# A change to a kernel

A Trainium2 kernel in raw Bass for eight cores. Each change is traced through the code before it is run; then its result is given, and at the end why.

## The inputs

From the reference program:

~~~python
D_MODEL = 1024
BATCH = 1
SEQ = 16384
DEPTH = 1
DEC_BATCH = 2
DEC_SEQ = 8192
PAST_LEN = 128
N_GROUPS = 3
WINDOWS = (128, 512, 2048)
DILATIONS = (1, 4, 16)
HEADS_PER_GROUP = 8
HEAD_DIM = 64
ATTN_WIDTH = HEADS_PER_GROUP * HEAD_DIM
QKV_WIDTH = N_GROUPS * ATTN_WIDTH
CONV_WIDTH = 512
CONV_K = 3
N_BRANCH = 2
IN_WIDTH = 3 * QKV_WIDTH + ATTN_WIDTH + 4 * CONV_WIDTH + N_BRANCH * D_MODEL
RMS_EPS = 1e-6
NEG_BIG = -1e30
kernel_name = "hybrid_dilated_attn_shortconv_encoder"
def setup_inputs(seed: int = 0) -> dict:
    key = jax.random.key(seed)
    ks = jax.random.split(key, 10)
    f32 = jnp.float32
    x_prompt = jax.random.normal(ks[0], (BATCH, SEQ, D_MODEL), f32)
    x_sample = jax.random.normal(ks[1], (DEC_BATCH, DEC_SEQ, D_MODEL), f32)
    norm_g = 1.0 + 0.02 * jax.random.normal(ks[2], (DEPTH, D_MODEL), f32)
    w_in = jax.random.normal(ks[3], (DEPTH, D_MODEL, IN_WIDTH), f32) * D_MODEL ** -0.5
    b_gate = 0.01 * jax.random.normal(ks[4], (DEPTH, N_BRANCH * D_MODEL), f32)
    conv_w = jax.random.normal(ks[5], (DEPTH, CONV_K, CONV_WIDTH), f32) * CONV_K ** -0.5
    w_attn_out = jax.random.normal(ks[6], (DEPTH, ATTN_WIDTH, D_MODEL), f32) * ATTN_WIDTH ** -0.5
    w_conv_out = jax.random.normal(ks[7], (DEPTH, CONV_WIDTH, D_MODEL), f32) * CONV_WIDTH ** -0.5
    w_o = jax.random.normal(ks[8], (DEPTH, D_MODEL, D_MODEL), f32) * D_MODEL ** -0.5
    final_g = 1.0 + 0.02 * jax.random.normal(ks[9], (D_MODEL,), f32)
    return {"x_prompt": x_prompt, "x_sample": x_sample, "norm_g": norm_g, "w_in": w_in,
            "b_gate": b_gate, "conv_w": conv_w, "w_attn_out": w_attn_out,
            "w_conv_out": w_conv_out, "w_o": w_o, "final_g": final_g}
~~~

## The kernel

This version passes the check below. Parts that the changes do not touch are left out, as marked.

~~~python
import contextlib
import dataclasses
import typing
import numpy as np
import ml_dtypes
import concourse.bass as bass
import concourse.mybir as mybir
from concourse.bass_utils import run_bass_kernel_spmd
F32 = mybir.dt.float32
BF16 = mybir.dt.bfloat16
AF = mybir.ActivationFunctionType
ALU = mybir.AluOpType
# ... lines 13 to 17 left out
NOWN = 2048
WIN = 4096
XROWS = 6144
NI = XROWS // 16
EPS = 1e-6
DIL = (1, 4, 16)
VB_T = 192
# ... lines 25 to 28 left out
UNITS = [(0, 0), (0, 1), (0, 2)] + [(hp, g) for hp in (1, 2, 3) for g in (2, 0, 1)]
FIRST_CONV = (1, 0)
# ... lines 31 to 47 left out
        for t, base in enumerate((-64, 64)):
# ... lines 49 to 64 left out
    def __init__(self, sem, by=1):
        self.sem, self.by, self.n = sem, by, 0
        self.now, self.last = {}, None
    def up(self, *keys):
        self.n += self.by
        for k in keys:
            assert k not in self.now, k
            self.now[k] = self.n
        return self.sem, self.by
    def at(self, *key):
        if self.last is None:
            return self.sem, 0
        return self.sem, self.last[key]
    def counted(self):
        self.last, self.now, self.n = self.now, {}, 0
# ... lines 80 to 88 left out
    def ap(self, col, dims, p0=0, npart=128):
        key = (col, tuple(map(tuple, dims)), p0, npart)
        if key not in self.memo:
            self.memo[key] = bass.AP(self.t, self.off + p0 * self.ps + col, [[self.ps, npart]] + [list(d) for d in dims])
        return self.memo[key]
    def cols(self, c0, n, p0=0, npart=128):
        return self.ap(c0, [[1, n]], p0, npart)
# ... lines 96 to 122 left out
def build_program():
# ... lines 124 to 134 left out
    with contextlib.ExitStack() as es:
        def sb(name, shape, dt):
            return es.enter_context(nc.sbuf_tensor(name, shape, dt))
        def signal(name, by=1):
            return Signal(es.enter_context(nc.semaphore(name)), by)
        YB = 119 * 1024
        hnT_t = sb("hnT", [128, 8 * WIN], BF16)
        wbf_t = sb("wbf", [128, 8 * 1024], BF16)
        et_t = sb("et", [128, 2 * 1536], BF16)
        Y_t = sb("Y", [128, YB // 2], BF16)
        cf_t = sb("cf", [128, 64], F32)
        stat_t = sb("stat", [128, 32], F32)
# ... lines 147 to 150 left out
        ps_t = es.enter_context(nc.psum_tensor("ps", [128, 4096], F32))
        hnT, wbf, etv, cf, stat = (Buf(t[:]) for t in (hnT_t, wbf_t, et_t, cf_t, stat_t))
        cbf, patt, ex, ue = (Buf(t[:]) for t in (cbf_t, patt_t, ex_t, ue_t))
        ident = cbf.cols(384, 128)
        def yb(kb, nbytes, dt):
            lo = int(kb * 1024)
            assert lo % 32 == 0 and lo + nbytes <= YB, (kb, nbytes)
            a = Y_t[:, lo // 2:(lo + nbytes) // 2]
            return Buf(a.bitcast(F32) if dt == F32 else a)
        bankv = [Buf(ps_t[:, 512 * b:512 * (b + 1)]) for b in range(8)]
        bankb = [Buf(ps_t[:, 512 * b:512 * (b + 1)].bitcast(BF16)) for b in range(8)]
        bank2 = [Buf(ps_t[:, 512 * b:512 * (b + 2)]) for b in range(7)]
        gattn = yb(0, 16384, BF16)
        gconv = yb(16, 16384, BF16)
# ... lines 165 to 168 left out
        accV = yb(80, 16384, F32)
# ... lines 170 to 182 stand in the diff
        woV = yb(72, 16384, BF16)
# ... lines 184 to 186 left out
        XN = {k: yb(k, 2048, BF16) for k in (24, 26, 30, 80, 82, 84, 86)}
        jk0, jk1, jk3 = yb(28, 2048, BF16), yb(116, 2048, BF16), yb(20, 2048, BF16)
        fgV = [yb(112, 4096, F32), yb(16, 4096, F32)]
        xt3 = [(104, 108, 0, 4, 8, 12, 16, 64, 68), (104, 0, 4, 8, 12, 24, 28)]
        grow, one, idle = yb(96, 4096, F32), yb(100, 512, F32), yb(100.5, 1024, BF16)
        g_in, ones = grow.cols(0, 1024, 0, 1), one.cols(0, 128, 0, 1)
        filled, fence = signal("bank_filled"), signal("first_row_tiles_done")
        act_freed, dve_freed = signal("bank_freed_by_act"), signal("bank_freed_by_dve")
        act_made, dve_made, pool_made = signal("made_by_act"), signal("made_by_dve"), signal("made_by_pool")
        w_in = [signal("weights_in%d" % i, 16) for i in range(8)]
        x_in = {k: signal("x_in%d" % k, 16) for k in XT}
        y_out = [{k: signal("y_out%d_%d" % (h, k), 16) for k in xt3[h]} for h in range(2)]
# ... lines 199 to 202 left out
        vt_turned, carried = signal("values_turned", 16), signal("edges_carried", 16)
        kept = [signal("edges_kept%d" % i, 16) for i in range(2)]
        gb1_in, wo_in = signal("norm_vector_again_in", 16), signal("output_weights_in", 16)
# ... lines 206 to 231 left out
        def unit_group(h, u):
            return 24 * h + u + (h == 0 and u > 0)
# ... lines 234 to 263 left out
        def step(kind, **k):
            steps.append(Step(kind, **k))
            return steps[-1]
        def bank(by, among=None):
            b = among if isinstance(among, int) else min(among or ring["r"], key=lambda x: (ring["at"][x], x))
            ring["i"] += 1
            ring["at"][b] = ring["i"]
            turn_of[b] += 1
            freer[b, turn_of[b]] = by
            return b, turn_of[b]
        def wload(k, js=None, behind=None):
            js = [j for j in (range(4) if js is None else js) if k < 48 and j < len(blocks[k])]
            for j in js:
                s = place(k, j)
                loads_of_place[s] += 1
                load_of[k, j] = (s, loads_of_place[s])
                step("wload", name=(s, loads_of_place[s]), c=blocks[k][j] // 128, x=behind)
        used = set()
        def weights(k, js, banks):
            out = []
            for j in js:
                s, n = load_of[k, j]
                out.append((s, n, (s, n) not in used))
                used.add((s, n))
                last_of_load[s, n] = banks[-1]
            return tuple(out)
        def proj(name, k, j, parts, copies, by="act", among=None, **kw):
# ... lines 291 to 426 left out
        tiles = []
        used_xt, used_xn = {}, {}
        def tile(loads, places, xt, xn, by="dve"):
# ... lines 430 to 438 left out
        own_tiles = [tile([(R16[p] * NI + 64, [(1, 128)], 0, 128)], [(p * 256 + 64, [[1, 128]], 0, [[1, 128]])],
                          XT0[p % 7], XN0[p % 3], "act" if p in (4, 8, 11) else "dve") for p in range(16)]
        near = [span(j, (48, 192), 16, (12, 20, 4, 8)[j], XN0[(16 + j) % 3], "act") for j in range(4)]
        beside = tile([((own0(1) + 128), [(1, 1)], 0, 1)], [], 12, XN0[20 % 3])
        XT0H = (20, 4, 8, 12, 104, 108)
        far = [span(c, i0s, n, XT0H[i % 6], XN0[(21 + i) % 3], "act" if i % 2 else "dve") for i, (c, i0s, n) in enumerate(
            (c, i0s, n) for c in range(4) for i0s, n in (((0,), 32), ((32, 208), 16), ((224,), 32)))]
# ... lines 446 to 455 left out
        def normed(t, kind="norm"):
            step(kind, x=t)
            if t.i in next_in and next_in[t.i].i < 21:
                step("load", x=next_in[t.i])
# ... lines 460 to 485 stand in the diff
        QKV = {"v": (2, vtV, 64, "act"), "k": (1, ktV[0], 64, "dve"), "q": (0, qtV[0], 0, "act")}
        qkv_bank = {}
        def qkv_block(what, p):
            j, buf, c0, by = QKV[what]
            c, x = p // 4, p % 4
            if x == 0:
                qkv_bank[what] = bank(by)
            by_blocks((what, 0, 0, c), 0, j, c, qkv_bank[what],
                      lambda bv: [(buf.ap(c0 + 16 * c, [[4, 4], [64, 32], [1, 4]]), bv.ap(*I4))], by=by, only=(x,))
# ... lines 495 to 500 left out
        step("warm", c=4)
# ... lines 502 to 529 stand in the diff
        def conv_blocks(c, between):
            bs = [conv_bank(j) for j in range(4)]
# ... lines 532 to 547 stand in the diff
            qkv_block("v", 4 + x)
# ... lines 549 to 554 left out
        def own_qkv(what, c):
            j, buf, c0, by = QKV[what]
# ... lines 557 to 603 stand in the diff
        late_fin = []
        def attention_block(h, u, c, last=None):
# ... lines 606 to 617 left out
        def fin_gate(h, k, hp, cc, th):
            bs = (bank("dve"),)
            w = weights(k, (3,), bs)
            step("gate", h=h, hp=hp, c=cc, banks=bs, weights=w, x=th, products=lambda banks: [
# ... lines 622 to 632 stand in the diff
            pending.setdefault((h, u), []).extend(steps[a:])
        pending[0, 0] = [s for s in steps if s.kind in ("proj", "values_turn") and s.ends]
# ... lines 635 to 640 stand in the diff
                k2 = unit_group(h, u + 2) if u < 11 else conv_group(h, FIRST_CONV[h]) + 1
                if gi == 1 and h * 4 + hp + 1 < 8:
                    step("score_factors", c=h * 4 + hp + 1)
                nxt = []
# ... lines 645 to 651 stand in the diff
                        nxt = held + nxt
                per = -(-len(nxt) // 4) if u < 11 else 1
                if gi == 2 and u < 11:
# ... lines 655 to 665 stand in the diff
                        fin_gate(h, k, fhp, cc, thV[cc % 2])
                        fin_rest(h, fhp, cc, thV[cc % 2])
                    if (h, u, c) == (0, 0, 2):
                        for t in far[:6]:
                            step("load", x=t)
# ... lines 671 to 691 stand in the diff
                            step("ones", h=h, u=u + 1, x=done)
                            step("edge_masks", h=h, u=u + 1, x=done)
                        for un, f in nxt[:per]:
# ... lines 695 to 705 stand in the diff
            w = FIRST_CONV[h]
            ring["r"] = tuple(range(8))
            for ct in range(w, 4):
                if (h, ct) == (0, 3):
                    step("norm_vector_again")
# ... lines 711 to 725 stand in the diff
                    step("final_norm_vector", h=0)
                if dt_ in (5, 6):
                    step("output_weights", h=h, c=dt_ - 5)
                if dt_ == 6:
# ... lines 730 to 763 stand in the diff
            if 3 <= n < 19:
                step("square", x=later[n - 3])
                step("root", x=later[n - 3])
            if 4 <= n < 20:
                step("norm", x=later[n - 4])
                step("turn_later", x=later[n - 4])
        def out_tile(h, p, b0):
            return step("out", h=h, c=p, banks=tuple(bank("dve", b) for b in b0))
        for h in range(NHALF):
# ... lines 773 to 776 left out
            if h == 0:
                ring["r"] = (0, 1, 4, 5)
                wload(24 + 1)
                for c in range(4):
# ... lines 781 to 787 stand in the diff
                    o = out_tile(0, p, ((2, 3), (6, 7))[p % 2])
                    if p:
                        step("scale", h=0, c=p - 1)
                        if p + 8 < 16:
                            step("out_load", h=0, c=p + 8)
# ... lines 793 to 803 stand in the diff
                step("final_norm_vector", h=1)
                for p in range(15):
# ... lines 806 to 813 stand in the diff
                        step("scale", h=1, c=13)
# ... lines 815 to 818 left out
        def freed(b, t):
            return (act_freed if freer[b, t] == "act" else dve_freed).at(b, t)
        def key_of(s):
            return s.banks[-1]
        def emptied_last(ready, by):
            mine = [s for s in ready if s.kind in ("proj", "values_turn") and s.ends and s.by == by]
            return mine[-1].banks[0] if mine else None
# ... lines 826 to 841 left out
        def values(s, pv, phase):
            par, pr = s.u % 2, prV[s.name[0] % 2]
            for wide in (True, False):
                for x in range(4):
                    _, lo, hi = tiles_of(s.g, s.c, x)
                    for rt in range(2):
                        hh = rt ^ phase
                        t = (1 - rt) if wide else rt
                        c0 = 0 if wide else 64 * rt
                        n = 128 if wide else 64
                        yield (hh, bankv[pv[hh][0]].cols(x * 128 + c0, n),
                               vbV[par].cols((lo, hi)[t] * VB_T + 64 * hh, 128, 64 * rt, 64),
                               pr.cols(hh * 1024 + x * 256 + t * 128 + c0, n, 64 * rt, 64),
                               wide and x == 0 and phase == 0, phase == 1 and not wide and x == 3)
        def tensor(pe):
            fences = 0
            for s in steps:
# ... lines 859 to 882 left out
                elif s.kind in ("proj", "conv_product", "gate"):
                    (b, t), = s.banks
                    for p, n, fresh in s.weights:
                        if fresh:
# ... lines 887 to 892 stand in the diff
                    for out, w, x, start, stop in s.products(s.banks):
# ... lines 894 to 899 stand in the diff
                elif s.kind == "placed_by_dma":
                    for tile_ in s.x:
                        pe.wait_ge(*xn_turned[tile_.xn].at("own", tile_.i))
# ... lines 903 to 910 left out
                elif s.kind == "values_turn":
                    (b, t), = s.banks
                    if s.x[0] == 0:
                        for by, sig in (("act", act_freed), ("dve", dve_freed)):
                            key = emptied_last([r for r in steps[:steps.index(s)] if r.kind == "proj" and r.name[0] == "v"], by)
                            if key:
                                pe.wait_ge(*sig.at(*key))
                    pe.wait_ge(*freed(b, t - 1))
                    for j, x in enumerate(range(*s.x)):
                        ins = pe.transpose(out=bankb[b].cols(j * 128, 128), in_=vtV.cols(128 * x, 128), identity=ident)
# ... lines 921 to 959 stand in the diff
                            ins = pe.matmul(out, lhsT=w, rhs=x, start=True, stop=True, skip_group_check=True)
                            if full:
                                ins.then_inc(*filled.up((b, of_bank[b])))
# ... lines 963 to 979 left out
                elif s.kind in ("gates", "attn_out", "conv_out"):
# ... lines 981 to 987 left out
                    for (b, t), products in zip(s.banks, s.products(s.banks)):
# ... lines 989 to 991 left out
                        ins.then_inc(*filled.up((b, t)))
                elif s.kind == "placed_later":
                    pe.wait_ge(*dve_made.at("segment_in", 3))
                    for k in (80, 84):
# ... lines 996 to 1004 stand in the diff
                        for d_ in range(8):
# ... lines 1006 to 1009 left out
        def scalar(act):
            squares = 0
            for s in steps:
# ... lines 1013 to 1017 left out
                elif s.kind == "square":
# ... lines 1019 to 1022 left out
                    if squares:
                        act.wait_ge(*act_made.at("square", squares - 1))
                    act.activation(out=junk.cols(0, 1024, 0, rows), in_=XT[t.xt].cols(0, 1024, 0, rows), func=AF.Square,
# ... lines 1026 to 1031 stand in the diff
                    for i, (hcol, hd, pcol, pd) in enumerate(s.x.places):
                        ins = act.activation(out=hnT.ap(hcol, [[WIN, 8]] + hd), in_=bankb[b].ap(pcol, [[128, 8]] + pd),
                                             func=AF.Copy)
                    ins.then_inc(*act_freed.up((b, t), ("placed", s.x.i)))
                elif s.kind == "proj" and s.by == "act" and s.ends:
                    (b, t), = s.banks
# ... lines 1038 to 1043 stand in the diff
                    (b, t), = s.banks
                    n = s.x[1] - s.x[0]
                    act.wait_ge(*filled.at(b, t))
# ... lines 1047 to 1082 left out
                elif s.kind == "gate":
                    (b, t), = s.banks
                    act.wait_ge(*filled.at(b, t))
                    n = 16 * s.h + 4 * s.hp + s.c
                    if n > 1:
# ... lines 1088 to 1094 stand in the diff
                    act.wait_ge(*dve_freed.at("gather", 48 * s.h + 12 * s.hp + 8 + s.c, 1))
                    if n > 1:
                        act.wait_ge(*dve_made.at("fin", n - 2))
# ... lines 1098 to 1143 left out
        def vector(dve):
            for s in steps:
# ... lines 1146 to 1167 left out
                elif s.kind in ("norm", "norm_halves"):
# ... lines 1169 to 1178 left out
                    if before is not None:
# ... lines 1180 to 1183 left out
                        else:
                            dve.wait_ge(*filled.at("turned", before.i))
                    dve.wait_ge(*pool_made.at("root", t.i))
                    for x, (c0, n) in enumerate(halves):
                        dve.scalar_tensor_tensor(out=XN[t.xn].cols(c0, n, 0, rows), in0=XT[t.xt].cols(c0, n, 0, rows),
# ... lines 1189 to 1200 stand in the diff
                    for hcol, hd, pcol, pd in s.x.places:
                        ins = dve.tensor_copy(out=hnT.ap(hcol, [[WIN, 8]] + hd), in_=bankb[b].ap(pcol, [[128, 8]] + pd))
                    ins.then_inc(*dve_freed.up((b, t), ("placed", s.x.i)))
# ... lines 1204 to 1235 left out
                elif s.kind == "conv_end":
# ... lines 1237 to 1253 left out
                    U = lambda r0, nr, c0: u_.ap(r0 * 130 + c0, [[130, nr], [1, 128]])
                    A = lambda r0, nr: ca.ap(r0 * 128, [[128, nr], [1, 128]])
# ... lines 1256 to 1295 left out
                elif s.kind == "gate":
                    (b, t), = s.banks
                    n = 16 * s.h + 4 * s.hp + s.c
                    th = s.x.cols(0, 512)
# ... lines 1300 to 1313 stand in the diff
                        ins = dve.tensor_tensor(out=r, in0=accV.cols(c0, 512, p0, 64), in1=r, op=ALU.mult)
                    ins.then_inc(*dve_made.up(("weighted", n)))
# ... lines 1316 to 1341 left out
                elif s.kind in ("out", "out_part"):
# ... lines 1343 to 1347 left out
                    dve.wait_ge(*filled.at(*s.banks[-1]))
# ... lines 1349 to 1365 stand in the diff
                elif s.kind == "sum_last":
                    i = len(tiles) + 31
                    dve.wait_ge(*act_made.at("out", 1, 15, 512))
# ... lines 1369 to 1548 left out
        pieces_of, last_turn = {}, {}
        for s in steps:
            if s.kind == "proj" and s.ends:
                pieces_of.setdefault(s.name[1:3], []).append(s)
            if s.kind == "values_turn":
# ... lines 1554 to 1559 stand in the diff
        for x in signals:
# ... lines 1561 to 1599 left out
    for (sid, t0, S) in lay:
# ... lines 1601 to 1619 left out
~~~

## The check

Each version is built for the chip and then run in the instruction-level simulator with its race detector on. The run must end, and the outputs must be finite and agree with the reference within bounds. A version can fail by a data race, a semaphore race, a deadlock, NaN or inf, wrong values, a read of memory that it has not written, or a refusal by the build. The simulator fills memory that was never written with NaN and refuses most reads of bytes that still belong to an earlier tile. The race detector takes semaphore waits and drains, with what follows from them, as order. Queue order serves between TensorE's matmuls and transposes, except in the row-tile case below; on another engine it does not order a compute instruction's write after an earlier compute instruction's read, whatever the distance. It also counts as data races, when nothing orders them, two engines on one PSUM bank and 32-partition quadrant, reads included; two matmuls from different row tiles of one tiling mode into one bank and quadrant; and two Pool instructions in which different Q7 cores both read or both write the same 16 partitions, the cores being counted from each operand's start partition. A wait on an engine's compute instruction covers its earlier compute instructions. Most reads of SBUF or PSUM bytes last written under another tensor's name are refused, padding included.

## Change 1, to the kernel above

~~~diff
--- before.py
+++ after.py
@@ -170,13 +170,14 @@
         prV = [yb(96 + 4 * i, 4096, BF16) for i in range(2)]
         rscV = [yb(104 + 2 * i, 2048, F32) for i in range(2)]
         thV = [yb(108 + 2 * i, 2048, F32) for i in range(2)]
-        thL = thV + [yb(116.5, 2048, F32), yb(54, 2048, F32)]
+        thL = thV + [yb(48.25, 2048, F32), yb(54, 2048, F32)]
         vtV = yb(112, 5120, BF16)
         vtV2 = yb(22, 5120, BF16)
-        conv_buf = [(yb(32, 8320, F32), yb(40.25, 8192, F32), [yb(48.25 + 2 * i, 2048, F32) for i in range(2)],
-                     [yb(112 + 2 * i, 2048, F32) for i in range(2)], yb(56, 8192, F32)),
-                    (yb(56, 8320, F32), yb(64.5, 8192, F32), [yb(72.5 + 2 * i, 2048, F32) for i in range(2)],
-                     [yb(76.5, 2048, F32), yb(117, 2048, F32)], yb(104, 8192, F32))]
+        hcV = [yb(117, 2048, F32), yb(50.25, 2048, F32)]
+        conv_th = [yb(112 + 2 * i, 2048, F32) for i in range(2)]
+        conv_buf = [(yb(32, 8320, F32), yb(40.25, 8192, F32), hc, conv_th, yb(56, 8192, F32)) for hc in (hcV[::-1], hcV)]
+        first_conv_buf = (yb(56, 8320, F32), yb(64.5, 8192, F32), [yb(72.5 + 2 * i, 2048, F32) for i in range(2)],
+                          [yb(76.5, 2048, F32), yb(117, 2048, F32)], yb(104, 8192, F32))
         mergedV = yb(32, 32768, BF16)
         tgaV = [yb(64 + 4 * i, 2048, F32) for i in range(2)]
         tgcV = [yb(66 + 4 * i, 2048, F32) for i in range(2)]
@@ -460,26 +461,28 @@
         def turn(t, b=None):
             bs = (bank(t.by, b),)
             step("turn", banks=bs, by=t.by, x=t)
-        def conv_bank(j):
-            return bank(("act", "dve", "dve", "dve")[j])
+        def conv_bank(j, b=None):
+            return bank(("act", "dve", "dve", "dve")[j], b)
         conv_n = [0]
         def conv_gate(h, ct, cc, bs, buf):
             step("conv", h=h, g=ct, c=cc, banks=bs, x=(buf, conv_n[0]))
             conv_n[0] += 1
-        def conv_chunk(h, ct, cc, buf):
-            bs = [conv_bank(j) for j in range(4)]
+        def conv_products(h, ct, cc, last_two=(None, None)):
+            bs = [conv_bank(j, b) for j, b in zip(range(4), (None, None, *last_two))]
             for b, j in zip(bs, (0, 1, 3, 2)):
                 conv_product(h, ct, cc, b, j)
-            conv_gate(h, ct, cc, bs, buf)
+            return bs
+        def conv_chunk(h, ct, cc, buf):
+            conv_gate(h, ct, cc, conv_products(h, ct, cc), buf)
         def conv_product(h, ct, cc, b, j):
             w = weights(conv_group(h, ct), (j,), (b,))
             step("conv_product", banks=(b,), weights=w, products=lambda banks: [
                 (bankv[banks[0][0]].cols(0, 512), lhs(w[0][0], kt), own_rhs(h, kt, cc), kt == 0, kt == 7)
                 for kt in range(8)])
-        def conv_end(h, ct, buf):
+        def conv_end(h, ct, buf, at=(None, None)):
             bs, w = (), ()
             if h == 0:
-                bs = (bank("act"), bank("dve"))
+                bs = (bank("act", at[0]), bank("dve", at[1]))
                 w = weights(conv_group(h, ct), (0, 1), bs)
             step("conv_end", h=h, g=ct, banks=bs, weights=w, x=(buf, conv_n[0]))
             conv_n[0] += h == 0
@@ -502,28 +505,30 @@
         step("norm_vector", banks=(bank("act", 6), bank("act", 7)))
         step("warm", c=26)
         wload(0, (0,), behind=own_tiles[0])
-        step("square", x=own_tiles[0])
-        step("root", x=own_tiles[0])
+        for t in own_tiles[:2]:
+            step("square", x=t)
+            step("root", x=t)
         ring["r"] = (0, 1, 4, 6, 7)
+        normed(own_tiles[0], "norm_halves")
         for p in range(4):
             t = own_tiles[p]
-            step("square", x=own_tiles[p + 1])
+            step("square", x=own_tiles[p + 2])
             if p < 3:
                 wload(1, ((0, 1, 3)[p],), behind=own_tiles[p + 1])
             else:
                 wload(1, (2,), behind=own_tiles[4])
-            step("root", x=own_tiles[p + 1])
-            normed(t, "norm_halves")
+            step("root", x=own_tiles[p + 2])
             for x in range(2):
-                step("turn_half", banks=(bank("dve", 2 + x),), by="dve", c=x, x=t)
-            qkv_block("v", p)
-            qkv_block("k", p)
-            if p < 3:
-                step("warm", c=2)
-            if p == 2:
-                for x in range(3):
-                    qkv_block("q", x)
-                step("warm", c=2)
+                step("turn_half", banks=(bank(("act", "dve")[x], 2 + x),), by=("act", "dve")[x], c=x, x=t)
+            normed(own_tiles[p + 1], "norm_halves" if p < 3 else "norm")
+            if p:
+                qkv_block("v", p - 1)
+                qkv_block("k", p - 1)
+            step("warm", c=2)
+        qkv_block("v", 3)
+        qkv_block("k", 3)
+        for x in range(3):
+            qkv_block("q", x)
         step("masks")
         step("edge_masks", h=0, u=0)
         qkv_block("q", 3)
@@ -532,16 +537,14 @@
             for n, (b, j) in enumerate(zip(bs, (0, 1, 3, 2))):
                 between[n]()
                 by_blocks((), 1, j, c, b, kind="conv_product")
-            conv_gate(0, 0, c, bs, conv_buf[1])
+            conv_gate(0, 0, c, bs, first_conv_buf)
         def tile_on(t, b):
             def f():
-                normed(t)
                 turn(t, b)
+                normed(tiles[t.i + 1])
                 step("square", x=tiles[t.i + 2])
                 step("root", x=tiles[t.i + 2])
             return f
-        step("square", x=own_tiles[5])
-        step("root", x=own_tiles[5])
         conv_blocks(0, [tile_on(own_tiles[4 + x], 2 + x % 2) for x in range(4)])
         ring["r"] = (0, 1, 4, 6, 7)
         for x in range(4):
@@ -557,47 +560,46 @@
             proj((what, 0, 0, c), 0, j, lambda bv: [(lambda kt: own_rhs(0, kt, c), bv.cols(0, 512))],
                  lambda bv: [(buf.ap(c0 + 16 * c, [[4, 4], [64, 32], [1, 4]]), bv.ap(*I4))], by=by)
         def turned_on(t):
-            normed(t)
             step("turn_by_dma", x=t)
+            normed(tiles[t.i + 1])
             step("square", x=tiles[t.i + 2])
             step("root", x=tiles[t.i + 2])
+        wload(2, (2,))
         step("placed", x=own_tiles[8:12])
         bs = [None] * 4
         for n, what in enumerate("vkq"):
+            turned_on(own_tiles[12 + n])
             own_qkv(what, 2)
-            turned_on(own_tiles[12 + n])
+        turned_on(own_tiles[15])
         for n, j in enumerate((0, 1, 3, 2)):
             bs[n] = conv_bank(n)
             conv_product(0, 0, 2, bs[n], j)
-            if n == 0:
-                turned_on(own_tiles[15])
-        conv_gate(0, 0, 2, bs, conv_buf[1])
+        conv_gate(0, 0, 2, bs, first_conv_buf)
         step("placed_by_dma", x=own_tiles[12:])
         for what in "vkq":
             own_qkv(what, 3)
         bs = [None] * 4
         for n, j in enumerate((0, 1, 3, 2)):
             bs[n] = conv_bank(n)
-            normed(near[n])
             turn(near[n], 2 + n % 2)
-            if n < 2:
-                step("square", x=near[n + 2])
-                step("root", x=near[n + 2])
+            if n < 3:
+                normed(near[n + 1])
+                step("square", x=tiles[near[n].i + 2])
+                step("root", x=tiles[near[n].i + 2])
+            else:
+                step("norm", x=beside)
             conv_product(0, 0, 3, bs[n], j)
-        conv_gate(0, 0, 3, bs, conv_buf[1])
-        step("square", x=beside)
-        step("root", x=beside)
-        step("norm", x=beside)
+        conv_gate(0, 0, 3, bs, first_conv_buf)
         step("beside", banks=(bank("dve", 2),), by="dve", x=beside)
         step("score_factors", c=0)
-        conv_end(0, 0, conv_buf[1])
         step("placed", x=near)
         edge0("v", 0, 0, 2, vtV)
         edge0("k", 0, 0, 1, ktV[0])
+        conv_end(0, 0, first_conv_buf)
         for a, b in ((0, 6), (6, 12), (12, 17)):
             step("values_turn", banks=(bank("act"),), x=(a, b))
         step("keep", h=0, u=0, hp=0, g=0)
-        wload(2)
+        wload(2, (0, 1))
         n_block = [0]
         block_of = {}
         pending = {}
@@ -622,11 +624,13 @@
                 (bankv[banks[0][0]].cols(0, 512), lhs(w[0][0], kt), own_rhs(h, kt, cc), kt == 0, kt == 7) for kt in range(8)])
         fin_n = [0]
         def fin_rest(h, hp, cc, th):
+            step("fin_reciprocals", h=h, hp=hp, c=cc, x=(th, fin_n[0]))
             step("fin", h=h, hp=hp, c=cc, x=(th, fin_n[0]))
             fin_n[0] += 1
         last = None
         far_at = {(0, 3): (0,), (1, 0): (1, 2), (1, 1): (3, 4, 5), (1, 2): (6, 7, 8), (1, 3): (9, 10, 11)}
         held = []
+        ahead = {}
         def unit_step(h, u, f):
             a = len(steps)
             f()
@@ -635,6 +639,8 @@
         def attention(h):
             nonlocal last, held
             fin = {}
+            if h == 0:
+                begin_unit(0, 1, 2)
             for u in range(12):
                 hp, g = UNITS[u]
                 gi = u % 3
@@ -645,7 +651,7 @@
                 if u < 11:
                     if (h, u) != (0, 2):
                         wload(k2)
-                    nxt = [(u + 1, f) for f in unit_pieces(h, u + 1, vtV)]
+                    nxt = (ahead.pop((h, u + 1), None) or [(u + 1, f) for f in unit_pieces(h, u + 1, vtV)])
                     if (h, u) == (0, 1):
                         nxt, held = nxt[:-4], nxt[-4:]
                     if (h, u) == (0, 2):
@@ -655,11 +661,8 @@
                     for cc, at in enumerate(((u, 1), (u, 3), (u + 1, 1), (u + 1, 3))):
                         fin[at] = (cc, hp, k2)
                 for c in range(4):
-                    if u == 11 and c == 1:
-                        wload(k2, (0, 1, 2))
-                    if u == 11 and c == 3:
-                        for cc in range(4):
-                            fin_gate(h, unit_group(h, 11), 3, cc, thL[cc])
+                    if u == 11 and c in (1, 3):
+                        wload(k2, (0, 1, 2) if c == 1 else (3,))
                     last = attention_block(h, u, c, last)
                     if (u, c) in fin:
                         cc, fhp, k = fin[u, c]
@@ -671,21 +674,34 @@
                         for t in far[:3]:
                             step("square", x=t)
                             step("root", x=t)
-                        for t in far[:2]:
-                            step("norm", x=t)
-                            step("load", x=far[t.i - far[0].i + 6])
+                        for i in range(3):
+                            step("norm", x=far[i])
+                            step("load", x=far[i + 6])
+                        step("square", x=far[3])
+                        step("root", x=far[3])
                     if h == 0:
                         for i in far_at.get((u, c), ()):
                             turn(far[i], next_of_ring())
+                            if i + 4 < 12:
+                                step("square", x=far[i + 4])
+                                step("root", x=far[i + 4])
                             if i + 3 < 12:
-                                step("square", x=far[i + 3])
-                                step("root", x=far[i + 3])
-                            if i + 2 < 12:
-                                step("norm", x=far[i + 2])
-                                if i + 8 < 12:
-                                    step("load", x=far[i + 8])
+                                step("norm", x=far[i + 3])
+                                if i + 9 < 12:
+                                    step("load", x=far[i + 9])
                     if u == 11:
-                        conv_chunk(h, FIRST_CONV[h], c, conv_buf[0])
+                        cc = (1, 2, None, 3)[c]
+                        if cc:
+                            beyond = conv_products(h, FIRST_CONV[h], cc)
+                        if c:
+                            step("fin_reciprocals", h=h, hp=3, c=c - 1, x=(thL[c - 1], fin_n[0]))
+                        if cc:
+                            conv_gate(h, FIRST_CONV[h], cc, beyond, conv_buf[h])
+                        for x in ((0,), (1,), (2, 3), ())[c]:
+                            fin_gate(h, unit_group(h, 11), 3, x, thL[x])
+                        if c:
+                            step("fin", h=h, hp=3, c=c - 1, x=(thL[c - 1], fin_n[0]))
+                            fin_n[0] += 1
                     else:
                         if c == 0:
                             done = last.x["pv"][0] if last.x["pv"] else last.banks[3]
@@ -695,11 +711,20 @@
                             unit_step(h, un, f)
                         nxt = nxt[per:]
                     if (h, u, c) == (0, 2, 0):
-                        wload(k2)
-            wload(k2, (3,))
+                        wload(k2, (3, 0, 1, 2))
+                if u < 10:
+                    begin_unit(h, u + 2, 1)
+                elif u == 10:
+                    step("settled", h=h)
+                    conv_chunk(h, FIRST_CONV[h], 0, conv_buf[h])
             pv = tuple(bank("dve", (0, 1, 6, 7)) for e in range(2))
             step("last_values", h=h, x={"prev": last, "pv": pv})
             last = None
+        def begin_unit(h, u, n):
+            pieces = [(u, f) for f in unit_pieces(h, u, vtV)]
+            for un, f in pieces[:n]:
+                unit_step(h, un, f)
+            ahead[h, u] = pieces[n:]
         def next_of_ring():
             return min(ring["r"], key=lambda x: (ring["at"][x], x))
         def conv(h):
@@ -711,15 +736,16 @@
                 if ct > w:
                     wload(conv_group(h, ct) + 1)
                     for cc in range(4):
-                        conv_chunk(h, ct, cc, conv_buf[0])
-                        if ct - w in (1, 2) and cc % 2:
-                            i = 2 * (ct - w - 1) + cc // 2
-                            fin_rest(h, 3, i, thL[i])
-                conv_end(h, ct, conv_buf[0])
+                        conv_chunk(h, ct, cc, conv_buf[h])
+                        if (ct - w, cc) == (1, 1):
+                            fin_rest(h, 3, 3, thL[3])
+                conv_end(h, ct, conv_buf[h])
         def merge(h):
             base = 24 * h + 16
             ring["r"] = tuple(range(8))
-            parts = []
+            chunk = {}
+            FIRST = (((0, "gates"), (0, "attn_out")), ((1, "gates"), (1, "attn_out")),
+                     ((2, "gates"), (0, "conv_out"), (1, "conv_out"), (2, "attn_out"), (2, "conv_out")))
             for dt_ in range(8):
                 wload(base + dt_ + 1)
                 if h == 0 and dt_ == 5:
@@ -730,34 +756,28 @@
                     for p in range(2 - h):
                         step("out_load", h=h, c=p)
                 for cc in range(4):
-                    bs = tuple(bank(e) for e in ("act", "act", "dve", "dve"))
-                    w = weights(base + dt_, (0, 1, 2), bs)
-                    for j, kind in enumerate(("gates", "attn_out", "conv_out")):
-                        parts.append((kind, merge_product(kind, h, cc, bs, w)))
-                    parts.append(("merge", dict(h=h, g=dt_, c=cc, banks=bs, name=(h, dt_, cc))))
-                    if (dt_, cc) == (0, 0):
-                        continue
-                    if (dt_, cc) == (0, 1):
-                        parts = [parts[i] for i in (0, 1, 4, 5, 2, 3, 6, 7)]
-                    for kind, kw in parts:
-                        step(kind, **kw)
-                    parts = []
+                    n = 4 * dt_ + cc
+                    chunk[n] = (dt_, cc, {})
+                    for kind in FIRST[n] if n < 3 else ((n, "gates"), (n, "attn_out"), (n, "conv_out")):
+                        merge_product(h, kind[1], *chunk[kind[0]])
+                        if kind[1] == "conv_out":
+                            d, c, bs = chunk[kind[0]]
+                            step("merge", h=h, g=d, c=c, banks=bs["gates"] + bs["attn_out"] + bs["conv_out"], name=(h, d, c))
                     if h == 0:
-                        for n in ((0, 1) if (dt_, cc) == (0, 1) else (4 * dt_ + cc,)):
-                            pace(n)
-        def merge_product(kind, h, cc, bs, w):
+                        pace(n)
+        def merge_product(h, kind, dt_, cc, bs):
+            k = 24 * h + 16 + dt_
+            bs[kind] = (bank("act"), bank("act")) if kind == "gates" else (bank("dve"),)
+            w = weights(k, (0, 1) if kind == "gates" else (2,), bs[kind])
             def products(banks):
-                bv = [bankv[b].cols(0, 512) for b, _ in bs]
+                bv = [bankv[b].cols(0, 512) for b, _ in banks]
                 if kind == "gates":
                     return [[(bv[i], lhs(w[i][0], kt), own_rhs(h, kt, cc), kt == 0, kt == 7) for kt in range(8)]
                             for i in range(2)]
                 j = ("attn_out", "conv_out").index(kind)
-                gv = (gattn, gconv)[j]
-                return [[(bv[2 + j], wbf.cols(w[2][0] * 1024 + (4 * j + ct) * 128, 128),
-                          gv.cols(ct * NOWN + cc * 512, 512), ct == 0, ct == 3) for ct in range(4)]]
-            mine = {"gates": (0, 1), "attn_out": (2,), "conv_out": (3,)}[kind]
-            return dict(h=h, c=cc, banks=tuple(bs[i] for i in mine), products=products,
-                        weights=w[:2] if kind == "gates" else w[2:])
+                return [[(bv[0], wbf.cols(w[0][0] * 1024 + (4 * j + ct) * 128, 128),
+                          (gattn, gconv)[j].cols(ct * NOWN + cc * 512, 512), ct == 0, ct == 3) for ct in range(4)]]
+            step(kind, h=h, c=cc, banks=bs[kind], products=products, weights=w)
         def pace(n):
             if n < 16:
                 step("load_later", c=n, x=later[n])
@@ -781,7 +801,6 @@
                     step("segment_in", c=c)
                 for p in range(2, 9):
                     step("out_load", h=0, c=p)
-                step("placed_later")
                 nxt = unit_pieces(1, 0, vtV2)
                 nxt = nxt[:4] + nxt[6:14] + nxt[4:6] + nxt[14:]
                 for p in range(16):
@@ -793,11 +812,14 @@
                     if p == 12:
                         step("ones", h=1, u=0, x=o.banks[1])
                         step("edge_masks", h=1, u=0, x=o.banks[1])
+                    if p == 4:
+                        step("placed_later")
                     if p >= 4 and nxt:
                         unit_step(1, 0, nxt.pop(0))
                 step("scale", h=0, c=15)
                 for f in nxt:
                     unit_step(1, 0, f)
+                begin_unit(1, 1, 5)
             else:
                 for p in range(1, 7):
                     step("out_load", h=1, c=p)
@@ -806,8 +828,8 @@
                     out_tile(1, p, (2 * (p % 4), 2 * (p % 4) + 1))
                     if 0 < p < 14:
                         step("scale", h=1, c=p - 1)
-                        if p + 6 < 16:
-                            step("out_load", h=1, c=p + 6)
+                        if 7 <= p + 5 < 16:
+                            step("out_load", h=1, c=p + 5)
                 for x, (b, c0, n) in enumerate(((6, 0, 512), (7, 512, 256), (0, 768, 256))):
                     step("out_part", c=x, banks=(bank("dve", b),), x=(c0, n))
                     if x == 0:
@@ -887,6 +909,8 @@
                             pe.wait_ge(*w_in[p].at(n))
                     if s.x is not None and s.kind != "gate":
                         for tile_ in s.x:
+                            if tile_.i < 4:
+                                pe.wait_ge(*act_freed.at("first half placed", tile_.i))
                             pe.wait_ge(*(act_freed if tile_.by == "act" else dve_freed).at("placed", tile_.i))
                     if s.begins and t > 1:
                         pe.wait_ge(*freed(b, t - 1))
@@ -894,6 +918,10 @@
                         ins = pe.matmul(out, lhsT=w, rhs=x, start=start, stop=stop)
                     if s.ends:
                         ins.then_inc(*filled.up((b, t)))
+                elif s.kind == "settled":
+                    pe.wait_ge(*vt_turned.at(s.h, 11))
+                    if s.h == 0:
+                        pe.wait_ge(*kept[0].at(10))
                 elif s.kind == "placed":
                     for tile_ in s.x:
                         pe.wait_ge(*(act_freed if tile_.by == "act" else dve_freed).at("placed", tile_.i))
@@ -921,39 +949,38 @@
                     ins.then_inc(*filled.up((b, t)))
                 elif s.kind in ("block", "last_values"):
                     prev, pv = s.x["prev"], s.x["pv"]
+                    if s.kind == "last_values" and s.h == 0:
+                        pe.wait_ge(*kept[1].at(11))
+                    if prev is not None:
+                        if prev.c == 0:
+                            pe.wait_ge(*pool_made.at("ones", s.h, s.u))
+                            pe.wait_ge(*dve_made.at("edge_masks", s.h, s.u))
+                            if s.g != 2 and (s.h, s.u) != (0, 0):
+                                pe.wait_ge(*vt_turned.at(s.h, s.u))
+                        for b, t in pv:
+                            pe.wait_ge(*freed(b, t - 1))
+                        pe.wait_ge(*dve_made.at("mask", prev.name[0], 1))
+                        for hh, out, w, x, start, stop in values(prev, pv, 0):
+                            ins = pe.matmul(out, lhsT=w, rhs=x, start=start, stop=stop, skip_group_check=True)
+                        ins.then_inc(*fence.up(s.name or ("last", s.h)))
                     if s.kind == "block":
+                        if s.c == 0:
+                            if s.h == 1:
+                                pe.wait_ge(*carried.at(s.u))
+                            if (s.h, s.u) == (1, 0):
+                                pe.wait_ge(*dve_made.at("scaled", 0, 15))
+                            if (s.h, s.u) == (1, 1):
+                                for p in range(9, 16):
+                                    pe.wait_ge(*y_out[0][xt3[0][p % 9]].at(0, p))
+                            if s.h == 0 and s.u > 0:
+                                pe.wait_ge(*kept[(s.u - 1) % 2].at(s.u - 1))
                         for by, sig in (("act", act_freed), ("dve", dve_freed)):
                             key = emptied_last(s.x["ready"], by)
                             if key:
                                 pe.wait_ge(*sig.at(*key))
-                        if s.c == 0:
-                            pe.wait_ge(*pool_made.at("ones", s.h, s.u))
-                            pe.wait_ge(*dve_made.at("edge_masks", s.h, s.u))
-                            if s.g != 2 and (s.h, s.u) != (0, 0):
-                                pe.wait_ge(*vt_turned.at(s.h, s.u))
-                            if s.h == 1:
-                                pe.wait_ge(*carried.at(s.u))
-                            if (s.h, s.u) == (1, 0):
-                                pe.wait_ge(*dve_made.at("scaled", 0, 15))
-                                for k in (64, 68):
-                                    pe.wait_ge(*y_out[0][k].at(0, 7 + (k == 68)))
-                            if (s.h, s.u) == (1, 1):
-                                for p in range(9, 16):
-                                    pe.wait_ge(*y_out[0][xt3[0][p % 9]].at(0, p))
-                        if s.c == 0 and s.h == 0 and s.u > 0:
-                            pe.wait_ge(*kept[(s.u - 1) % 2].at(s.u - 1))
-                        for b, t in s.banks if s.c == 0 else s.banks[1::2]:
+                        for b, t in s.banks[1::2]:
                             if t > 1:
                                 pe.wait_ge(*freed(b, t - 1))
-                    elif s.h == 0:
-                        pe.wait_ge(*kept[1].at(11))
-                    if prev is not None:
-                        pe.wait_ge(*dve_made.at("mask", prev.name[0], 1))
-                        for b, t in pv:
-                            pe.wait_ge(*freed(b, t - 1))
-                        for hh, out, w, x, start, stop in values(prev, pv, 0):
-                            ins = pe.matmul(out, lhsT=w, rhs=x, start=start, stop=stop, skip_group_check=True)
-                        ins.then_inc(*fence.up(s.name or ("last", s.h)))
                     if s.kind == "block":
                         of_bank = dict(s.banks)
                         for b, full, out, w, x in scores(s):
@@ -996,9 +1023,10 @@
                         pe.wait_ge(*xn_turned[k].at("later", 12 + (k == 84) * 2))
                 elif s.kind in ("out", "out_part"):
                     p, h = (s.c, s.h) if s.kind == "out" else (15, 1)
-                    if s.kind == "out" and p == 0:
-                        pe.wait_ge(*dve_made.at("merged", h, 7, 3))
-                        pe.wait_ge(*wo_in.at(h, 1))
+                    if s.kind == "out" and p % 4 == 0:
+                        pe.wait_ge(*dve_made.at("merged", h, 7, p // 4))
+                        if p == 0:
+                            pe.wait_ge(*wo_in.at(h, 1))
                     spans = [(512 * i, 512) for i in range(2)] if s.kind == "out" else [s.x]
                     for (b, t), (c0, n) in zip(s.banks, spans):
                         pe.wait_ge(*freed(b, t - 1))
@@ -1026,6 +1054,12 @@
                                    scale=1.0 / 32, accum_out=stat.cols(2 * (t.i % 16), 1, 0, rows)
                                    ).then_inc(*act_made.up(("square", squares), ("square of", t.i)))
                     squares += 1
+                elif s.kind == "turn_half" and s.by == "act":
+                    (b, t), = s.banks
+                    (hcol, hd, pcol, pd), = s.x.places
+                    act.wait_ge(*filled.at(b, t))
+                    act.activation(out=hnT.ap(4 * s.c * WIN + hcol, [[WIN, 4]] + hd), in_=bankb[b].ap(pcol, [[128, 4]] + pd),
+                                   func=AF.Copy).then_inc(*act_freed.up((b, t), ("first half placed", s.x.i)))
                 elif s.kind == "turn" and s.by == "act":
                     (b, t), = s.banks
                     act.wait_ge(*filled.at(b, t))
@@ -1038,6 +1072,12 @@
                     act.wait_ge(*filled.at(b, t))
                     if s.name[1:] in ((0, 1, 4), (0, 1, 0)) and s.name[0] != "v":
                         act.wait_ge(*dve_made.at("conv_end", 0, 0))
+                    if s.name[0] == "v" and s.name[1:3] in turn_before and s is pieces_of[s.name[1:3]][0]:
+                        act.wait_ge(*vt_turned.at(*turn_before[s.name[1:3]]))
+                        if s.name[1:3] == (1, 1):
+                            act.wait_ge(*dve_made.at("scaled", 0, 15))
+                            for k in (64, 68):
+                                act.wait_ge(*y_out[0][k].at(0, 7 + (k == 68)))
                     (out, in_), = s.copies(s.banks)
                     act.activation(out=out, in_=in_, func=AF.Copy).then_inc(*act_freed.up((b, t)))
                 elif s.kind == "values_turn":
@@ -1088,7 +1128,7 @@
                         act.wait_ge(*dve_made.at("fin", n - 2 if s.hp < 3 else 16 * s.h + 11))
                     act.activation(out=s.x.cols(0, 512), in_=bankv[b].cols(0, 512), func=AF.Tanh,
                                    scale=0.5).then_inc(*act_made.up(("gate_tanh", n)))
-                elif s.kind == "fin":
+                elif s.kind == "fin_reciprocals":
                     n = s.x[1]
                     rsc = rscV[n % 2]
                     ca, cb = s.c * 512, NOWN + s.c * 512
@@ -1189,12 +1229,12 @@
                                                  scalar=stat.cols(2 * (t.i % 16) + 1, 1, 0, rows),
                                                  in1=gb.cols(c0, n, 0, rows), op0=ALU.mult, op1=ALU.mult
                                                  ).then_inc(*dve_made.up(("norm", t.i, x), *([("normed", t.i)] if c0 + n == 1024 else [])))
-                elif s.kind == "turn_half":
+                elif s.kind == "turn_half" and s.by == "dve":
                     (b, t), = s.banks
                     (hcol, hd, pcol, pd), = s.x.places
                     dve.wait_ge(*filled.at(b, t))
                     dve.tensor_copy(out=hnT.ap(4 * s.c * WIN + hcol, [[WIN, 4]] + hd), in_=bankb[b].ap(pcol, [[128, 4]] + pd)
-                                    ).then_inc(*dve_freed.up((b, t), *([("placed", s.x.i)] if s.c else [])))
+                                    ).then_inc(*dve_freed.up((b, t), ("placed", s.x.i)))
                 elif s.kind == "turn" and s.by == "dve":
                     (b, t), = s.banks
                     dve.wait_ge(*filled.at(b, t))
@@ -1300,14 +1340,17 @@
                     dve.wait_ge(*act_made.at("gate_tanh", n))
                     dve.scalar_tensor_tensor(out=th, in0=th, scalar=1.0, in1=bankv[b].cols(0, 512), op0=ALU.add,
                                              op1=ALU.mult).then_inc(*dve_freed.up((b, t)))
-                elif s.kind == "fin":
-                    th, n = s.x[0].cols(0, 512), s.x[1]
+                elif s.kind == "fin_reciprocals":
+                    n = s.x[1]
                     rsc = rscV[n % 2]
                     dve.wait_ge(*act_made.at("denominators", n))
                     for j in range(2):
                         r = rsc.cols(256 * j, 256)
                         ins = dve.reciprocal(out=r, in_=r)
                     ins.then_inc(*dve_made.up(("reciprocals", n)))
+                elif s.kind == "fin":
+                    th, n = s.x[0].cols(0, 512), s.x[1]
+                    rsc = rscV[n % 2]
                     dve.wait_ge(*dve_made.at("reciprocals", n))
                     for p0, c0 in ((0, s.c * 512), (64, NOWN + s.c * 512)):
                         r = rsc.cols(0, 512, p0, 64)
@@ -1349,17 +1392,15 @@
                     dve.scalar_tensor_tensor(out=xt, in0=bank2[min(s.banks[0][0], 6)].cols(0, 1024) if s.kind == "out"
                                              else bankv[s.banks[0][0]].cols(0, n), scalar=0.5, in1=xt, op0=ALU.mult,
                                              op1=ALU.add).then_inc(*dve_freed.up(*s.banks, ("residual", h, p, c0)))
-                    if s.kind == "out":
-                        i = len(tiles) + 16 * h + p
-                        dve.wait_ge(*act_made.at("root", h, p))
-                        dve.reciprocal(out=stat.cols(2 * (i % 16) + 1, 1), in_=stat.cols(2 * (i % 16), 1)
-                                       ).then_inc(*dve_made.up(("reciprocal", h, p)))
                 elif s.kind == "scale":
                     p, h = s.c, s.h
                     i = len(tiles) + 16 * h + p
                     xt = XT[xt3[h][p % len(xt3[h])]].cols(0, 1024)
                     if p == 0:
                         dve.wait_ge(*fg_in[h].at("in"))
+                    dve.wait_ge(*act_made.at("root", h, p))
+                    dve.reciprocal(out=stat.cols(2 * (i % 16) + 1, 1), in_=stat.cols(2 * (i % 16), 1)
+                                   ).then_inc(*dve_made.up(("reciprocal", h, p)))
                     dve.wait_ge(*dve_made.at("reciprocal", h, p))
                     dve.scalar_tensor_tensor(out=xt, in0=xt, scalar=stat.cols(2 * (i % 16) + 1, 1), in1=fgV[h].cols(0, 1024),
                                              op0=ALU.mult, op1=ALU.mult).then_inc(*dve_made.up(("scaled", h, p)))
@@ -1554,6 +1595,8 @@
                 pieces_of[0, 0].append(s)
             if s.kind == "vturn":
                 last_turn[s.h, s.u] = s
+        with_turns = list(last_turn)
+        turn_before = dict(zip(with_turns[1:], with_turns))
         programs = (("sync", sync), ("scalar", scalar), ("vector", vector), ("tensor", tensor), ("gpsimd", gpsimd))
         for _, program in programs:
             program(Count())
~~~

### Trace

1. Diff in order.
   - Buffers: `thL[2]` moves to 48.25 KiB. Both halves' conv buffers share 32–64, with `hcV` at 117 and 50.25. `first_conv_buf` keeps the old set.
   - Conv helpers: `conv_products` is split out. Optional bank arguments are added.
   - Prologue: tiles are normalised one ahead. `turn_half` is split between ACT and DVE. `wload(2,(2,))` comes early. `conv_end(0,0)` moves behind `edge0`.
   - Attention: `begin_unit` starts unit u+2 early. `settled` and the first conv chunk follow u=10. `fin` is split in two. Far tiles run one further ahead.
   - Merge: a new order `FIRST` for chunks 0–2, with a bank call per product.
   - Output: `placed_later` moves to p=4. The reciprocal moves from `out` to `scale`. `out` waits per chunk.
   - Engine code: PE waits in `block` are moved, and ACT gets waits before `v` copies.

2. Space. `gz` ends at 40.25+8 = 48.25. `thL[2]` takes 48.25–50.25, `hcV[1]` 50.25–52.25 and `thL[3]` 54–56. `hcV[0]` takes 117–119, and YB is 119 KiB, so 119·1024 satisfies the assert exactly. `vtV` is 112–117, so `conv_th` (112–116) overlaps it while `hcV[0]` does not. No allocation grows.

3. Can the early conv chunk overwrite `vtV` during its transposes? `settled` makes PE run `pe.wait_ge(*vt_turned.at(s.h, 11))` before the products. ACT's tanh waits on those products' banks, so the write of `conv_th` follows the last transpose of that half.

4. Which `hc` does that chunk use? `conv_n` counts four chunks and one end in the prologue, so the chunk has n=5. Half 0 has `hcV[::-1]`, whose index 1 is 117. Half 0 adds three more conv tiles of 5, so half 1 begins at n=20, and index 0 of `hcV` is 117 again. If parity selects the buffer, both early chunks avoid 50.25. The layout of `qtV`, `ktV` and `vbV` is left out, so their overlap with 32–64 is not visible. For half 0, `settled` also waits `kept[0].at(10)`.

5. `turn_half` by ACT. Half 0 of each of tiles 0–3 ups "first half placed" and half 1 ups "placed" on `dve_freed`, so the keys are unique. The PE reader gained `if tile_.i < 4: pe.wait_ge(*act_freed.at("first half placed", tile_.i))`. Both halves are waited for. ACT writes SBUF from PSUM as bf16, which is legal.

6. Prologue trips. Before the loop, tiles 0 and 1 are squared and tile 0 normed. p=0 squares tile 2, turns 0 and norms 1. p=3 squares tile 5, turns 3 and norms 4. `tile_on(4)` then turns 4, norms 5 and squares 6. Tile 15 through `turned_on` norms near[0], and near[3] is followed by the norm of `beside`, squared at n=2 as `tiles[near[2].i + 2]`. No tile is normed before its square. XN0 has three places, and the partly hidden `before` wait guards reuse.

7. `vtV` for unit (0,1): `begin_unit(0,1,2)` runs straight after `values_turn`, which reads `vtV` on PE. (0,1) may be the first key of `last_turn` and so have no predecessor. ACT's own `values_turn` steps wait `filled` for the last transposes before the new copies stand in its queue, so the old reads are done.

8. Later units. The first `v` copy waits `vt_turned.at(*turn_before[...])`, the preceding transposed unit. Those transposes depend on pieces issued earlier, because `per` clears a unit within four blocks. The exception is `held`, four pieces of unit (0,2) put off into u=2, while unit (0,3) begins after u=1. Does ACT then wait for a turn queued behind it? PE's `s.g != 2` test suggests that dilation-16 units have no such turn. The body of `unit_pieces` is left out, so this stays open, as does which buffer the first piece of a g=2 unit fills before the last values of unit u.

9. PE waits moved to `prev.c == 0`: "ones", "edge_masks" and `vt_turned` guard the `vbV` side, which on PE only `values` reads, and they now precede that read. `kept`, `carried` and the output-store waits stay at block c=0. The waits on 64 and 68 moved to ACT's first `v` copy of (1,1). PE meets them again through ring-bank reuse before later pieces.

10. Score banks: c=0 used to wait for every bank and now waits only for `s.banks[1::2]`. With a previous block, the mask wait covers its exponentials. At u=0 there is none. If the banks are 2 to 5, banks 2 and 4 get no direct wait.
    - Half 0: `emptied_last` waits on the last `values_turn` and the last DVE projection. Bank 2's `beside` copy is covered by PE's own wait for "beside" in `conv_end`, which stands before the block. Bank 4 matters only if `conv_end` took it for DVE. Rotating (0,1,4,5,6,7) gives 4 (ACT) and 6 (DVE) to `conv_end` and 5, 7, 0 to the transposes, whose wait covers ACT's earlier copy from bank 4.
    - Half 1: output pairs are freed together. Bank 4 may hold an early piece of (1,1); a wait on bank 5 covers it only if bank 5 was taken later on ACT. The hidden piece count decides.

11. u=11 fins. At c=1, `fin_reciprocals` for chunk 0 needs gather `48h+36+8+0`, done in block c=1, which is issued before it. `fin` for chunk 0 follows its gate, issued at c=0. Chunk 3 runs in `conv` at (1,1), after `last_values`. Gates wait for fin 16h+11, already issued. No cycle appears.

12. Merge. Chunks 0 and 1 take six banks and the gates of chunk 2 take two more. `conv_out` of chunk 0 needs a ninth, the oldest, a gate bank of chunk 0 freed by ACT. ACT's tanh needs only filled gates, unless a hidden wait says otherwise. `attn_out` 2 reuses the bank of `attn_out` 0, freed by merge 0, whose `conv_out` is already issued. The weight slot is fresh at `attn_out` 0 and its last use is a `conv_out`.

13. Output. Tile p reads columns of chunk p//4, and the wait is `merged(h,7,p//4)`; DVE order covers the earlier dt. `scale` waits the root, takes the reciprocal, then waits its own semaphore before the read, as the Trainium skill's VectorE page requires for a same-engine read after write. Load p+5 starts at 7 when p=2, so none is skipped.

14. Ranking. No certain fault follows from the printed lines. The riskiest new access is the block (1,0) score write to bank 4 without its own wait; it closes only through `s.banks[1::2]` and ACT order. Next is the early first piece of a g=2 unit. Either would surface as a data race. The waits added elsewhere match their new accesses, so a pass is the likelier forecast, with moderate doubt.

Verdict before the run: it passes the check (chance of passing: 60 in 100).

### Result

The version passed the check. It also gave the right result on a Trainium2 chip.

## Why change 1 passed

A near version failed with a data race:

~~~text
RaceCondition: Single-core race (core 0)
WRITE(Y) without proper synchronization with prior op READ(Y) which is DVE instruction #608, but this WRITE is only synchronized with DVE instructions through #604.
Prior Instruction I-4219 : DVE TensorScalarPtr out=[dt.float32@Y_set+4096:[[30464, 128], [1, 1024]]] in=[dt.float32@Y_set+4096:[[30464, 128], [1, 1024]], dt.float32@stat_set+1:[[32, 128], [1, 1]], dt.float32@Y_set+28672:[[30464, 128], [1, 1024]]] op0=AluOpType.mult reverse0=False op1=AluOpType.mult reverse1=False apply_transpose=False is_tensor_scalar_addr=False is_scalar_tensor_tensor=True is_tensor_tensor_scan=False negate_second_output=False  update:S[made_by_dve]++1
[cut]
~~~

From that version to this one:

~~~diff
--- before.py
+++ after.py
@@ -970,6 +970,4 @@
                             if (s.h, s.u) == (1, 0):
                                 pe.wait_ge(*dve_made.at("scaled", 0, 15))
-                                for k in (64, 68):
-                                    pe.wait_ge(*y_out[0][k].at(0, 7 + (k == 68)))
                             if (s.h, s.u) == (1, 1):
                                 for p in range(9, 16):
@@ -1077,4 +1075,8 @@
                     if s.name[0] == "v" and s.name[1:3] in turn_before and s is pieces_of[s.name[1:3]][0]:
                         act.wait_ge(*vt_turned.at(*turn_before[s.name[1:3]]))
+                        if s.name[1:3] == (1, 1):
+                            act.wait_ge(*dve_made.at("scaled", 0, 15))
+                            for k in (64, 68):
+                                act.wait_ge(*y_out[0][k].at(0, 7 + (k == 68)))
                     (out, in_), = s.copies(s.banks)
                     act.activation(out=out, in_=in_, func=AF.Copy).then_inc(*act_freed.up((b, t)))
~~~

The near version broke at the start of half 1's unit 1. `begin_unit(1, 1, 5)` issues five of its pieces after `step("scale", h=0, c=15)` and before the block of unit (1, 0). Its `v` copies on ACT write `vtV = yb(112, 5120, BF16)`, 112 to 117 KiB of Y. `scale` reads `fgV[0]`, 112 to 116 KiB.

The message shows that read: `Y_set+28672` in fp32 elements is 112 KiB. `Y_set+4096` is 16 KiB, the place of tiles 6 and 15 in `xt3[0]`; tile 15 is the likely one. The printed part of the message does not name the writer. All the order that the repair adds stands on ACT before its first `v` copy of (1, 1), so the write is that copy or one ordered behind it.

Of the engines that work on these pieces, the near version's printed lines make only PE wait for `scaled` 15, at `if (s.h, s.u) == (1, 0):` in the block, which stands behind those early pieces. The early copy therefore had no order after DVE #608, only through #604.

The passing version adds `act.wait_ge(*dve_made.at("scaled", 0, 15))` before that first copy. The two `y_out` waits move there from PE; they are for the stores of tiles 7 and 8, not for tile 15. Later ACT copies follow it in the queue. The deciding rule, that a write needs a wait to order it after another engine's read, comes from the message and the stated check.

The trace in hindsight. The forecast was right, but by no step that closed the real risk. Step 9 came nearest: it saw waits "moved to ACT's first `v` copy of (1,1)" yet named only 64 and 68, not the added `scaled` wait. Step 2 listed the overlap of `vtV` with `conv_th` but not with `fgV[0]`; step 14 ranked bank 4 first.



Steps 4, 8 and 10 rest on left-out lines (the buffer parity, `unit_pieces`, the score banks and `edge0` bank counts), and so does step 9's "ring-bank reuse". The pass settles for the simulator the deadlock doubt of step 8 and the bank doubts of step 10; which of ACT's early copies raced in the near version stays unnamed.

To carry over. When pieces of a later unit are issued earlier, list every other name for the bytes their copies write, and check that, before the first early copy, the copying engine waits for the last reader of those bytes, or for work that another engine issued behind its own wait for that reader, not that another engine waits later.
